# A change to a kernel

A Trainium2 kernel in raw Bass. Each change is traced through the code before it is run; then its result is given, and at the end why.

## The inputs

From the reference program:

~~~python
D_MODEL = 2048
BATCH = 1
SEQ = 256
DEPTH = 1
DEC_BATCH = 8
DEC_SEQ = 8
PAST_LEN = 256
PAGE_SIZE = 128
F32 = jnp.float32
N_META = 16
RMS_EPS = 1e-6
M_H = 4
M_DK = 128
M_DV = 256
M_CHUNK = 64
F_BIAS_INIT = 3.0
A_H = 8
A_DH = 128
IDX_H = 16
IDX_D = 64
TOPK_MAX = 256
Q_BLOCK = 128
REL_BUCKETS = 32
REL_MAX_DIST = 128
PEER_H = 8
PEER_DQ = 256
N_KEYS = 128
N_EXPERTS = N_KEYS * N_KEYS
PEER_TOPK = 16
PEER_BLOCK = 128
IN_SPLITS = (M_H * M_DK, M_H * M_DK, M_H * M_DV, M_H * M_DV, M_H, M_H,
             A_H * A_DH, A_H * A_DH, A_H * A_DH, IDX_H * IDX_D, IDX_D, IDX_H)
P_IN = sum(IN_SPLITS)
MIX = M_H * M_DV + A_H * A_DH
kernel_name = 'mlstm_dsa_peer_hybrid_step'
_drawn_inputs = setup_inputs
def setup_inputs(seed: int = 0) -> dict:
    key = jax.random.key(seed)
    ks = jax.random.split(key, 24)
    n_pages = PAST_LEN // PAGE_SIZE
    n_used = DEC_BATCH * n_pages
    n_pool = n_used + max(1, n_used // 4)
    def nrm(k, shape, s):
        return jax.random.normal(k, shape, F32) * s
    page_table = jax.random.permutation(ks[8], n_pool)[:n_used].reshape(DEC_BATCH, n_pages).astype(jnp.int32)
    return {
        'x_prompt': nrm(ks[0], (BATCH, SEQ, D_MODEL), 1.0),
        'x_sample': nrm(ks[1], (DEC_BATCH, DEC_SEQ, D_MODEL), 1.0),
        'cache_k': nrm(ks[2], (DEPTH, n_pool, PAGE_SIZE, A_H, A_DH), 1.0),
        'cache_v': nrm(ks[3], (DEPTH, n_pool, PAGE_SIZE, A_H, A_DH), 1.0),
        'cache_kidx': nrm(ks[4], (DEPTH, n_pool, PAGE_SIZE, IDX_D), 1.0),
        'state_C': nrm(ks[5], (DEPTH, DEC_BATCH, M_H, M_DK, M_DV), 0.1),
        'state_n': nrm(ks[6], (DEPTH, DEC_BATCH, M_H, M_DK), 0.1),
        'state_m': nrm(ks[7], (DEPTH, DEC_BATCH, M_H), 1.0),
        'page_table': page_table,
        'meta_tokens': nrm(ks[9], (N_META, D_MODEL), 1.0),
        'rel_bias': nrm(ks[10], (REL_BUCKETS, A_H), 0.5),
        'final_norm_g': 1.0 + nrm(ks[11], (D_MODEL,), 0.02),
        'norm1_g': 1.0 + nrm(ks[12], (DEPTH, D_MODEL), 0.02),
        'w_in': nrm(ks[13], (DEPTH, D_MODEL, P_IN), D_MODEL ** -0.5),
        'b_i': nrm(ks[14], (DEPTH, M_H), 0.1),
        'b_f': F_BIAS_INIT + nrm(ks[15], (DEPTH, M_H), 0.1),
        'mh_norm_g': 1.0 + nrm(ks[16], (DEPTH, M_H * M_DV), 0.02),
        'w_out': nrm(ks[17], (DEPTH, MIX, D_MODEL), MIX ** -0.5),
        'norm2_g': 1.0 + nrm(ks[18], (DEPTH, D_MODEL), 0.02),
        'peer_wq': nrm(ks[19], (DEPTH, D_MODEL, PEER_H * PEER_DQ), D_MODEL ** -0.5),
        'peer_k1': nrm(ks[20], (DEPTH, PEER_H, N_KEYS, PEER_DQ // 2), (PEER_DQ // 2) ** -0.5),
        'peer_k2': nrm(ks[21], (DEPTH, PEER_H, N_KEYS, PEER_DQ // 2), (PEER_DQ // 2) ** -0.5),
        'peer_u': nrm(ks[22], (DEPTH, N_EXPERTS, D_MODEL), D_MODEL ** -0.5),
        'peer_v': nrm(ks[23], (DEPTH, N_EXPERTS, D_MODEL), PEER_H ** -0.5),
    }
def setup_inputs(seed=0):
    import zlib
    import numpy as np
    out = dict(_drawn_inputs(seed))
    spreads = {}
    factors = {'final_norm_g': 8.423, 'b_f': 8.0, 'mh_norm_g': 3.107, 'norm2_g': 3.274}
    for name, (base, spread) in spreads.items():
        noise = np.random.default_rng([zlib.crc32(name.encode()), seed]).standard_normal(out[name].shape)
        drawn = base * np.exp(spread * noise) if base else spread * noise
        out[name] = __import__('jax').numpy.asarray(drawn.astype(out[name].dtype))
    for name, factor in factors.items():
        out[name] = (out[name] * factor).astype(out[name].dtype)
    return out
~~~

## The kernel

This version passes the check below. Parts that the changes do not touch are left out, as marked.

~~~python
from contextlib import ExitStack
import numpy as np
import concourse.bass as bass
from concourse import mybir
ALU = mybir.AluOpType
ACT = mybir.ActivationFunctionType
F32 = mybir.dt.float32
I32 = mybir.dt.int32
U32 = mybir.dt.uint32
FR = mybir.dt.float32r
AX_X = mybir.AxisListType.X
P = 128
D = 2048
KC = D // P
META, SEQ, SB, ST = 16, 256, 8, 8
TP = META + SEQ
TS = SB * ST
T = TP + TS
N = SEQ + TS
MH, DK, DV = 4, 128, 256
AH, DH = 8, 128
IH, ID = 16, 64
TOPK_P = 64
PAST, PAGE = 256, 128
TOPK_S = (PAST + ST) // 4
KS = PAST + ST
NK = 128
PH, PK = 8, 16
BUCKETS = 32
EPS = 1e-6
NEG = -1.0e30
GONE = -3.0e38
C_MQ, C_MK, C_MV, C_MO = 0, 512, 1024, 2048
C_IG, C_FG = 3072, 3076
C_AQ, C_AK, C_AV, C_IQ, C_IK, C_IW = 3080, 4104, 5128, 6152, 7176, 7240
J_MQ, J_MK, J_MV, J_MO, J_AQ, J_AK, J_AV, J_IQ = 0, 4, 8, 16, 24, 32, 40, 48
NJ = 56
NAT = [(0, 128), (128, 128), (256, 16), (TP, TS)]
XTILES = [(0, 128), (128, 128), (256, 80)]
NTILES = [(0, 128), (128, 128), (256, 64)]
BTW = 400
RW = 528
NU, NV, ND = 6, 6, 8
LAG = 20
HB = 16
LD = 256
SMALL_LOADS = 11
def bucket_of(rel):
    rel = np.maximum(rel, 0)
    half = BUCKETS // 2
    nf = np.maximum(rel, 1).astype(np.float32)
    scale = np.float32(np.log(128 / half))
    large = half + (np.log(nf / np.float32(half)).astype(np.float32) / scale * np.float32(BUCKETS - half)).astype(np.int32)
    return np.where(rel < half, rel, np.minimum(large, BUCKETS - 1))
def constants():
    p = np.arange(P)
    out = {}
    out["ident"] = np.eye(P)
    out["ones"] = np.ones((P, P))
    out["iota"] = np.tile(np.arange(P), (P, 1))
    s = np.arange(TP)
    out["causal_p"] = np.stack([np.where(s[None] <= META + 128 * i + p[:, None], 0, NEG) for i in range(2)], 1).reshape(P, -1)
    t = META + np.arange(SEQ)
    out["decay_p"] = np.stack([np.where(c + p[:, None] <= t[None], 0, NEG) for c, _ in NAT[:3]], 1).reshape(P, -1)
    r = np.arange(TS)
    same = r[:, None] // ST == r[None] // ST
    out["decay_s"] = np.where(same & (r[:, None] <= r[None]), 0, NEG)
    ks = np.arange(KS)
    out["causal_s"] = np.where(ks[None] <= PAST + (r % ST)[:, None], 0, NEG)
    out["head_row"] = (np.arange(MH)[:, None, None] == np.arange(MH)[None, :, None]).repeat(P, 2).reshape(MH, -1)
    out["spread_h"] = np.arange(IH)[:, None] == (p // ST)[None]
    out["same_t"] = (p % ST)[:, None] == np.tile(np.arange(ST), SB)[None]
    ht = np.arange(AH * ST)
    out["pick_b"] = ((r // ST)[:, None, None] == np.arange(SB)[None, :, None]) & ((r % ST)[:, None, None] == (ht % ST)[None, None])
    out["pick_b"] = out["pick_b"].reshape(TS, -1)
    out["flip"] = np.eye(P)[::-1]
    out["flip_t"] = np.kron(np.eye(AH), np.eye(ST)[::-1])
    out["bucket_hot"] = np.arange(BUCKETS)[:, None] == bucket_of(271 - np.arange(RW))[None]
    at, packed, col = {}, [], 0
    for name, a in out.items():
        at[name] = (col, a.shape)
        packed.append(np.pad(a.astype(np.float32), ((0, P - a.shape[0]), (0, 0))))
        col += a.shape[1]
    return at, np.concatenate(packed, 1)
def plan_jobs():
    jobs = []
    for i in range(3):
        jobs += [("x", i, q) for q in range(KC // 4)]
    jobs += [("gcols",), ("norm1",)]
    jobs += [("gate", 0), ("gate", 1), ("ik",), ("iw",), ("natki",)]
    jobs += [("nat", i, q) for i in range(4) for q in range(7)]
    jobs += [("cols",), ("wcol",), ("n0",), ("bias", 0), ("bias", 1)]
    for h in range(MH):
        jobs += [("mR", h)] + [("mS", h, j) for j in range(3)]
        jobs += [("mN", h, 0), ("mN", h, 1), ("mC", h)]
        jobs += [("mT", h, 0), ("mT", h, 1)]
# ... lines 97 to 120 left out
def build(nc, a, o, consts, const_at):
    JOB = plan_jobs()
    ctx = ExitStack()
    base = 16512
    def at(name, offset, shape, dt=F32):
        return nc.alloc_sbuf_tensor_at(name, shape, dt, offset=base + offset, align_bytes=4)
    def sem(name):
        return ctx.enter_context(nc.semaphore(name))
    U_DR, V_DR = a["peer_u"][0], a["peer_v"][0]
    ROUNDS = [PH * PK, PH * PK, PH * PK // 2]
    FIRST = [0, PH * PK, 2 * PH * PK]
    TOTAL = sum(ROUNDS)
    COLS = [P, P, TS]
    def tail_sync(sp, out, load_weights):
# ... lines 135 to 141 left out
        g = a["final_norm_g"]
        sp.dma_start(gf[:], bass.AP(tensor=g.tensor, offset=g.offset, ap=[[0, P], [1, D]])).then_inc(S["gf_in"], 16)
        for t, (c, w) in enumerate(NTILES):
            sp.wait_ge(S["y_done"], t + 1)
# ... lines 146 to 196 left out
    def tail_scalar(act, link, square_all, root, loop_copy):
        for q in range(4):
            b = take(act, ("k12", q))
            give(nc.scalar.copy(kT12[:, 4 * q:4 * q + 4, :], b[:].rearrange("p (n w) -> p n w", n=4)), ("k12", q))
        act.wait_ge(S["proj_lo"], 2 + 2 * 18)
        act.wait_ge(S["proj_hi"], 2 + 2 * 18)
        square_all(1, h1T, squares2, lambda c: None)
        root(("norm2",), 1, N)
        for k in range(KC):
            act.wait_ge(S["x2_done"], k + 1)
            nc.scalar.copy(x2h[:, k, :], x2[:, k, 0:N]).then_inc(S["x2h_done"], 1)
        loop_copy(3, qqT[:, :, 0:N])
        for i in range(3):
            for q in range(4):
                b = take(act, ("pS", i, q))
                give(nc.scalar.copy(sc[i][:, 4 * q:4 * q + 4, :], b[:].rearrange("p (n w) -> p n w", n=4)), ("pS", i, q))
        for i in range(3):
            for q in range(4):
                b = take(act, ("x2n", i, q))
                give(nc.scalar.copy(x2n[i][:, 512 * q:512 * q + 512], b[:]), ("x2n", i, q))
        def gate_exp(i):
            act.wait_ge(S["best_done"], i + 1)
            nc.scalar.activation(gate[i][:], gate[i][:], ACT.Exp).then_inc(S["gate_exp"], 1)
        def row_scale(t):
            acc, w = bank[4 * (t % 2):4 * (t % 2) + 4], COLS[t]
            act.wait_ge(S["acc_done"], FIRST[t] + ROUNDS[t])
            for d in range(4):
                ins = nc.scalar.activation(ynat[t][0:w, 512 * d:512 * d + 512], acc[d][0:w, :], ACT.Square, accum_out=ssq[0:w, d:d + 1])
            ins.then_inc(S["sums_sq"], 1)
            act.wait_ge(S["sums_ms"], t + 1)
            nc.scalar.activation(ssq[0:w, 0:1], ssq[0:w, 0:1], ACT.Sqrt).then_inc(S["sums_rms"], 1)
        gate_exp(0)
        for t in range(3):
            for h in range(ROUNDS[t] // HB):
                batch = FIRST[t] // HB + h
                cols = slice(HB * h, HB * h + HB)
                act.wait_ge(S["dot_done"], HB * (batch + 1))
                nc.scalar.activation(dots[t % 2][:, cols], dots[t % 2][:, cols], ACT.Gelu).then_inc(S["gelu_done"], 1)
                if t == 0 and h in (1, 4):
                    gate_exp(1 if h == 1 else 2)
                if t and h == 1:
                    row_scale(t - 1)
                act.wait_ge(S["coef_done"], batch + 1)
                for j in range(HB * h, HB * h + HB):
                    r = FIRST[t] + j
                    if r >= ND:
                        act.wait_ge(S["acc_done"], r - ND + 1)
                    src = ident if t < 2 else ident2[:]
                    nc.scalar.activation(diag[r % ND][:, 0:COLS[t]], src, ACT.Copy, scale=coef[t % 2][:, j:j + 1]).then_inc(S["diag_done"], 1)
        row_scale(2)
# ... lines 247 to 266 left out
    def tail_vector(dve, link, mean, loop_copy):
# ... lines 268 to 292 left out
        def candidates(i, k):
            if k % 4 == 0:
                evacuated(dve, ("pS", i, k // 4))
            for r in range(2):
                top = best[:, k, 8 * r:8 * r + 8]
                link(nc.vector.max(top, sc[i][:, k, :]))
                link(nc.vector.max_index(besti[:, k, 8 * r:8 * r + 8], top, sc[i][:, k, :]))
                if r == 0:
                    link(nc.vector.match_replace(sc[i][:, k, :], top, sc[i][:, k, :], GONE))
        def pair_sums(i):
            evacuated(dve, ("pS", 2, 3))
            cview = cand[:].rearrange("p h (k j) -> p h k j", k=PK)
            link(nc.vector.tensor_tensor(cview, rows4(side(best, 0)), cols4(side(best, 1)), ALU.add))
            link(nc.vector.tensor_copy(bestf[:], besti[:]))
        def best_pairs(i, h):
            for r in range(2):
                top = sums[:, h, 8 * r:8 * r + 8]
                link(nc.vector.max(top, cand[:, h, :]))
                link(nc.vector.max_index(pair[:, h, 8 * r:8 * r + 8], top, cand[:, h, :]))
                if r == 0:
                    link(nc.vector.match_replace(cand[:, h, :], top, cand[:, h, :], GONE))
        def places(i):
            nc.vector.tensor_tensor(gate[i][:], sums[:], sums[:, :, 0:1].to_broadcast([P, PH, PK]), ALU.subtract).then_inc(S["best_done"], 1)
            link(nc.vector.tensor_scalar(place[:, 0], pair[:], 4, None, ALU.logical_shift_right))
            link(nc.vector.tensor_scalar(place[:, 1], pair[:], 15, None, ALU.bitwise_and))
            link(nc.vector.tensor_copy(placef[:], place[:]))
        def key_of(n):
            link(nc.vector.tensor_tensor(equal[:], rows4(placef[:, n]), cols4(iota[:, 0:PK].rearrange("p (h k) -> p h k", h=1).to_broadcast([P, PH, PK])), ALU.is_equal))
            link(nc.vector.tensor_tensor(equal[:], equal[:], cols4(side(bestf, n)), ALU.mult))
            link(nc.vector.tensor_reduce(slot[:, n, :].rearrange("p (h k) -> p h k", h=PH), equal[:], AX_X, ALU.add))
# ... lines 323 to 336 left out
        def topk_step(i, u):
            if u < 2 * PH:
                candidates(i, u)
            elif u == 2 * PH:
                pair_sums(i)
            elif u <= 3 * PH:
                best_pairs(i, u - 2 * PH - 1)
            elif u == 3 * PH + 1:
                places(i)
            elif u <= 3 * PH + 3:
                key_of(u - 3 * PH - 2)
        STEPS = 3 * PH + 4
# ... lines 349 to 353 left out
        def coefficients(batch):
            t = 0 if batch < FIRST[1] // HB else 1 if batch < FIRST[2] // HB else 2
            h = batch - FIRST[t] // HB
            cols = slice(HB * h, HB * h + HB)
            weight = gate[t][:].rearrange("p h k -> p (h k)") if t < 2 else gate2[:]
            dve.wait_ge(S["gelu_done"], batch + 1)
            nc.vector.tensor_tensor(coef[t % 2][:, cols], dots[t % 2][:, cols], weight[:, cols], ALU.mult).then_inc(S["coef_done"], 1)
        def row_out(t):
            acc, w = bank[4 * (t % 2):4 * (t % 2) + 4], COLS[t]
            dve.wait_ge(S["sums_sq"], t + 1)
            link(nc.vector.tensor_reduce(gsum[0:w, 0:1], ssq[0:w, 0:4], AX_X, ALU.add))
            nc.vector.tensor_scalar(ssq[0:w, 0:1], gsum[0:w, 0:1], 1.0 / D, EPS, ALU.mult, ALU.add).then_inc(S["sums_ms"], 1)
            dve.wait_ge(S["sums_rms"], t + 1)
            link(nc.vector.reciprocal(gsum[0:w, 1:2], ssq[0:w, 0:1]))
# ... lines 368 to 396 left out
    with ctx:
# ... lines 398 to 402 left out
        small = 7232
        xT = at("xT", 8192, [P, KC, T])
        h1T = xT[:, :, META:T]
        PR = 29696
        CH = T * 4
        projT = at("projT", PR, [P, NJ, T])
        xnat = at("xnat", PR, [P, 3, D])
        WR = PR + NJ * CH
        wring = [at(f"wring{s}", WR + s * 16384, [P, KC, LD]) for s in range(2)]
        xnT = at("xnT", WR + 33024, [P, KC, T])
        mixT = at("mixT", WR + 33024, [P, KC, N])
        NR = WR + 33024 + KC * CH
        mv_nat = at("mv_nat", NR, [P, 4, MH, DV + 1])
        av_nat = at("av_nat", NR + 16448, [P, 4, AH * DH])
        mk_nat = at("mk_nat", NR + 32832, [P, 4, MH * DK])
        squares = [at(f"squares{s}", NR + s * CH, [P, T]) for s in range(2)]
        gate_w = at("gate_w", NR, [P, KC, 8])
        idx_w = at("idx_w", 2048, [P, KC, ID + IH])
        grow = at("grow", NR + 2 * CH + 5632, [56, P])
        WH3 = 187136
        xnh = at("xnh", NR + 512, [P, KC, T], FR)
        xnl = at("xnl", WR + 33024, [P, KC, T], FR)
        wh = {n: [at(f"wh{n}_{s}", o_ + 8192 * s, [P, KC, P], FR) for s in range(2)]
              for n, o_ in ((0, NR + 22016), (3, WH3))}
        wh[1] = wh[0]
        wl = [at(f"wl{s}", WR + s * 16384, [P, KC, LD], FR) for s in range(2)]
        CS = NR + 41024
        c1 = at("c1", CS, [P, const_at["bucket_hot"][0] - NC0])
        def const(name):
            c, shape = const_at[name]
            return c1[0:shape[0], c - NC0:c - NC0 + shape[1]]
# ... lines 434 to 438 left out
        mrow = at("mrow", rows + 3 * CH, [MH, T])
        li = at("li", rows + 4 * CH, [MH, T])
# ... lines 441 to 444 left out
        iwT = at("iwT", rows + 9 * CH, [IH, T])
# ... lines 446 to 453 left out
        bi = at("bi", small, [MH, 1])
        bf = at("bf", small + 4, [MH, 1])
# ... lines 456 to 462 left out
        ML = PR + J_MV * CH
# ... lines 464 to 468 left out
        AV = PR + J_AV * CH
        qz = at("qz", AV, [P, SB * (TS + ST)])
        kwz = at("kwz", AV + 2304, [TS, SB, DK])
        MX = WR + 33024
# ... lines 473 to 485 left out
        SI = PR + 16384
# ... lines 487 to 496 left out
        SW = NR + 16448
# ... lines 498 to 514 left out
        TK = 132096
# ... lines 516 to 522 left out
        QD = WR + 33024
# ... lines 524 to 528 left out
        gate = [at(f"gate{n}", 3584 + 512 * n, [P, PH, PK]) for n in range(3)]
# ... lines 530 to 540 left out
        bank = [ctx.enter_context(nc.psum_tensor(f"bank{i}", [P, 512], F32)) for i in range(8)]
        rb_dram = nc.dram_tensor("rb_dram", (AH, RW), F32).ap()
        bank_free = [sem(f"bank_free{i}") for i in range(8)]
        mm_ready = sem("mm_ready")
        S = {n: sem(n) for n in (
            "const_in", "ki_sent", "v_sent", "m_sent", "nsa_done", "attn_done", "small_in", "x_in",
            "gatew_in", "bhot_in", "bt_in", "act_step", "vec_step", "square", "square_used",
            "rnorm_sqrt", "rnorm_done", "xn_done", "xnh_done", "xnl_done", "w_hi", "w_lo", "w_in0", "w_in1",
            "proj_mm", "proj_lo", "proj_hi", "gates", "gates_ln", "rows_done", "rows_exp", "ones_set",
            "decay_done", "kw_done", "hn", "ssq", "rms", "cout_sent", "c_in0", "c_in1", "c_sent0", "c_sent1",
            "qz_zero", "kwz_done", "natk_sent0", "natk_sent1", "out_sent", "row_sent", "relu_used", "logit_done",
            "exp_done", "prob_done", "iqz_zero", "iqz_done", "kin_in0", "kin_in1", "wz_done", "keepS_done",
            "qpad_zero", "qpad_done", "k_in0", "k_in1", "v_in0", "v_in1", "logitS_done", "expS_done", "probS_done",
# ... lines 554 to 557 left out
        v_in = [sem(f"v_in_{n}") for n in range(NV)]
        def take(eng, key):
            eng.wait_ge(mm_ready, JOB[key] + 1)
            return bank[JOB[key] % 8]
        def give(ins, key):
            return ins.then_inc(bank_free[JOB[key] % 8], 1)
        def evacuated(eng, key):
            eng.wait_ge(bank_free[JOB[key] % 8], JOB[key] // 8 + 1)
        def banks_idle(eng, key, which=range(8)):
            for b in which:
                n = (JOB[key] - b) // 8 + 1
                if n > 0:
                    eng.wait_ge(bank_free[b], n)
# ... lines 571 to 576 left out
        scale_i = float(ID) ** -0.5 * float(IH) ** -0.5
# ... lines 578 to 580 left out
        def _(sp):
            def out(dst, src):
                outs_sent[0] += 1
                sp.dma_start(dst, src).then_inc(S["out_sent"], 16)
            def load_weights(n):
                w, col, iters = w_parts[n]
                with sp.Fori(0, iters) as i:
                    for s in range(2):
                        sp.wait_ge(S["proj_mm"], (i + w_first[n]) * 4 + 2 * (s + 1))
                        src = w.rearrange("(k p) n -> p k n", p=P)[:, :, bass.ds(i * (2 * LD) + (col + LD * s), LD)]
                        sp.dma_start(wring[s][:], src).then_inc(S[f"w_in{s}"], 16)
            sp.dma_start(c0[:], consts[:, 0:NC0]).then_inc(S["const_in"], 16)
            xp, xs, mt = a["x_prompt"][0], a["x_sample"].rearrange("b t d -> (b t) d"), a["meta_tokens"]
# ... lines 594 to 600 left out
            sp.dma_start(grow[48:56, :], a["mh_norm_g"][0].rearrange("(k p) -> k p", p=P)).then_inc(S["small_in"], 16)
            sp.dma_start(c1[:], consts[:, NC0:NC0 + c1.shape[1]]).then_inc(S["small_in"], 16)
            sp.dma_start(bi[:], a["b_i"].rearrange("a h -> h a")).then_inc(S["small_in"], 16)
            sp.dma_start(bf[:], a["b_f"].rearrange("a h -> h a")).then_inc(S["small_in"], 16)
            sp.dma_start(m0[:], a["state_m"][0].rearrange("b h -> h b"), allow_slow_non_contiguous=True).then_inc(S["small_in"], 16)
            sp.dma_start(pages[:], a["page_table"].rearrange("b g -> (b g)").rearrange("(a n) -> a n", a=1)).then_inc(S["small_in"], 16)
            sp.dma_start(nrow[:], a["state_n"][0].rearrange("b h d -> (b h) d")).then_inc(S["small_in"], 16)
            sp.dma_start(relb[:], a["rel_bias"]).then_inc(S["small_in"], 16)
            load_weights(0)
            w = a["w_in"][0].rearrange("(k p) n -> p k n", p=P)
            sp.wait_ge(S["xn_done"], KC)
            sp.dma_start(gate_w[:], w[:, :, C_IG:C_IG + 8]).then_inc(S["gatew_in"], 16)
            sp.dma_start(idx_w[:], w[:, :, C_IK:C_IK + ID + IH]).then_inc(S["gatew_in"], 16)
            load_weights(1)
            evacuated(sp, ("iw",))
            cb = const_at["bucket_hot"][0]
            sp.dma_start(bhot[:], consts[0:BUCKETS, cb:cb + RW]).then_inc(S["bhot_in"], 16)
            def rows_out(name, i, c=None):
                c0_, w_ = NAT[i]
                if i < 3:
                    dst = o[f"{name}_prompt"][0, 0]
                    dst = dst.rearrange("t h d -> t (h d)") if name != "kidx" else dst
                    dst = dst[c0_:c0_ + w_]
                else:
                    dst = o[f"{name}_sample"][0].rearrange("b t h d -> (b t) (h d)") if name != "kidx" \
                        else o[f"{name}_sample"][0].rearrange("b t d -> (b t) d")
                if c is not None:
                    dst = dst[:, c:c + 512]
                return dst
# ... lines 630 to 644 left out
            def load_C(h):
                s = h % 2
                sp.dma_start(C0[s][:, :, 0:DV], a["state_C"][0][:, h].rearrange("b k v -> k b v")).then_inc(S[f"c_in{s}"], 16)
# ... lines 648 to 652 left out
            for h in range(MH):
# ... lines 654 to 656 left out
                if h + 2 < MH:
                    sp.wait_ge(S[f"c_sent{s}"], 16 * (h // 2 + 1))
                    sp.wait_ge(S["nsa_done"], h + 1)
                    load_C(h + 2)
            sp.dma_start(o["m_prompt"][0].rearrange("a h -> h a"), mrow[:, TP - 1:TP], allow_slow_non_contiguous=True).then_inc(S["m_sent"], 16)
            sp.dma_start(o["m_sample"][0].rearrange("b h -> h b"),
                         mrow[:, TP:T].rearrange("h (b t) -> h b t", t=ST)[:, :, ST - 1], allow_slow_non_contiguous=True).then_inc(S["m_sent"], 16)
            evacuated(sp, ("nout",))
            out(o["n_prompt"][0, 0], nrow[0:MH, :])
# ... lines 666 to 670 left out
            src = bass.AP(tensor=rb_dram.tensor, offset=rb_dram.offset, ap=[[1, P], [RW, AH], [1, BTW]])
            sp.dma_start(bt_raw[:], src).then_inc(S["bt_in"], 16)
            for h in range(AH):
                src = bass.AP(tensor=rb_dram.tensor, offset=rb_dram.offset + RW * h + 8, ap=[[1, ST], [1, KS]])
                sp.dma_start(bs_raw[ST * h:ST * h + ST], src).then_inc(S["bt_in"], 16)
            page = [sp.value_load(pages[0:1, n:n + 1], min_val=0, max_val=a["cache_k"].shape[1] - 1) for n in range(2 * SB)]
            for b in range(SB):
# ... lines 678 to 697 left out
        def _(pe):
            def open_bank(key):
                if JOB[key] >= 8:
                    pe.wait_ge(bank_free[JOB[key] % 8], JOB[key] // 8)
                return bank[JOB[key] % 8]
            def close(mm):
                mm.then_inc(mm_ready, 1)
            def flip(out_, in_, rows):
                return pe.transpose(out_, in_, ident[0:rows, 0:rows])
            def norm_sum(key, turn, width, squares_):
                b = open_bank(key)
                for c in range(KC):
                    pe.wait_ge(S["square"], KC * turn + c + 1)
                    mm = pe.matmul(b[:, 0:width], ones, squares_[c % 2][:, 0:width], start=(c == 0), stop=(c == KC - 1))
                    if c < KC - 1:
                        mm.then_inc(S["square_used"], 1)
                close(mm)
            def weight_loop(n, rhs):
                first, iters, width = w_first[n], w_parts[n][2], N if n > 1 else T
                with pe.Fori(0, iters) as i:
                    for s in range(2):
                        if n == 2:
                            pe.wait_ge(S[f"w_in{s}"], (i + (first + 1)) * 16)
                        for c in range(2):
                            dst_ = bank[2 * s + c][:, 0:width]
                            if n != 2:
                                pe.wait_ge(S["w_lo"], i * 4 + (split_from[n] + 2 * s + c + 1))
                            pe.wait_ge(S["proj_lo" if s == 0 else "proj_hi"], (i + first) * 2 + (c + 1))
                            for k in range(KC):
                                if n == 2:
                                    mm = pe.matmul(dst_, wring[s][:, k, c * P:(c + 1) * P], rhs[:, k, :], start=(k == 0), stop=(k == KC - 1))
                                    continue
                                pe.matmul(dst_, wh[n][c][:, k, :], rhs[0][:, k, :], start=(k == 0), stop=False)
                                pe.matmul(dst_, wh[n][c][:, k, :], rhs[1][:, k, :], start=False, stop=False)
                                mm = pe.matmul(dst_, wl[s][:, k, c * P:(c + 1) * P], rhs[0][:, k, :], start=False, stop=(k == KC - 1))
                            mm.then_inc(S["proj_mm"], 1)
            def loop_read(n):
                done = 2 + 2 * (w_first[n] + w_parts[n][2])
                pe.wait_ge(S["proj_lo"], done)
                pe.wait_ge(S["proj_hi"], done)
            pe.sem_inc(S["proj_mm"], 4)
# ... lines 739 to 748 left out
            norm_sum(("norm1",), 0, T, squares)
            banks_idle(pe, ("norm1",), range(4))
            pe.wait_ge(S["xnl_done"], KC)
            weight_loop(0, (xnh, xnl))
            weight_loop(1, (xnh, xnl))
            loop_read(1)
            pe.wait_ge(S["gatew_in"], 32)
            for n in range(2):
                b = open_bank(("gate", n))
                for k in range(KC):
                    pe.matmul(b[0:MH, 0:T], gate_w[:, k, MH * n:MH * n + MH], xnh[:, k, :].bitcast(F32), start=(k == 0), stop=False)
                    mm = pe.matmul(b[0:MH, 0:T], gate_w[:, k, MH * n:MH * n + MH], xnl[:, k, :].bitcast(F32), start=False, stop=(k == KC - 1))
                close(mm)
            b = open_bank(("ik",))
            for e in range(2):
                for k in range(KC):
                    pe.matmul(b[ID * e:ID * e + ID, 0:T], idx_w[:, k, 0:ID], xnh[:, k, :].bitcast(F32), start=(k == 0), stop=False)
                    mm = pe.matmul(b[ID * e:ID * e + ID, 0:T], idx_w[:, k, 0:ID], xnl[:, k, :].bitcast(F32), start=False, stop=(k == KC - 1))
            close(mm)
            b = open_bank(("iw",))
            for k in range(KC):
                pe.matmul(b[0:IH, 0:T], idx_w[:, k, ID:ID + IH], xnh[:, k, :].bitcast(F32), start=(k == 0), stop=False)
                mm = pe.matmul(b[0:IH, 0:T], idx_w[:, k, ID:ID + IH], xnl[:, k, :].bitcast(F32), start=False, stop=(k == KC - 1))
            close(mm)
            b = open_bank(("natki",))
            evacuated(pe, ("ik",))
            for i, (c, w) in enumerate(NAT):
                mm = flip(b[0:w, ID * i:ID * i + ID], ikT[0:ID, c:c + w], ID)
            close(mm)
            for i, (c, w) in enumerate(NAT):
# ... lines 779 to 786 left out
            for j, (c, w) in enumerate(NAT):
                mm = flip(b[0:w, MH * j:MH * j + MH], crow[:, c:c + w], MH)
            for j, (c, w) in enumerate(NTILES):
                mm = flip(b[0:w, 16 + MH * j:16 + MH * j + MH], erow[:, META + c:META + c + w], MH)
            close(mm)
            b = open_bank(("wcol",))
            evacuated(pe, ("iw",))
            for i in range(2):
                mm = flip(b[:, IH * i:IH * i + IH], iwT[:, META + P * i:META + P * i + P], IH)
            close(mm)
            close(flip(open_bank(("n0",))[:, 0:SB * MH], nrow[:], SB * MH))
            pe.wait_ge(S["bhot_in"], 16)
            for n in range(2):
                b = open_bank(("bias", n))
# ... lines 801 to 853 left out
            close(flip(b[0:SB * MH, P:2 * P], nsa[:], P))
            pe.wait_ge(S["bt_in"], 16 * (1 + AH))
            for h in range(AH):
                close(pe.matmul(open_bank(("bt", h))[:, 0:BTW], const("flip"), bt_raw[:, h, :], start=True, stop=True))
# ... lines 858 to 939 left out
        def _(act):
            steps = [0]
            def link(ins):
                steps[0] += 1
                ins.then_inc(S["act_step"], 1)
                act.wait_ge(S["act_step"], steps[0])
            def square_all(turn, src, squares_, ready):
                for c in range(KC):
                    ready(c)
                    if c >= 2:
                        act.wait_ge(S["square_used"], (KC - 1) * turn + c - 1)
                    nc.scalar.activation(squares_[c % 2][:, 0:src.shape[2]], src[:, c, :], ACT.Square).then_inc(S["square"], 1)
            def root(key, turn, width):
                evacuated(act, key)
                nc.scalar.activation(rnorm[:, 0:width], rnorm[:, 0:width], ACT.Sqrt).then_inc(S["rnorm_sqrt"], 1)
            def loop_copy(n, dst):
                first, iters, width = w_first[n], w_parts[n][2], dst.shape[2]
                def high(i, c):
                    if c % 2 == 0:
                        act.wait_ge(S[f"w_in{c // 2}"], (i + (first + 1)) * 16)
                    act.wait_ge(S["proj_mm"], (i + first) * 4 + (c + 3))
                    nc.scalar.copy(wh[n][c % 2][:], wring[c // 2][:, :, P * (c % 2):P * (c % 2) + P]).then_inc(S["w_hi"], 1)
                with act.Fori(0, iters) as i:
                    high(i, 0)
                    high(i, 1)
                    for c in range(2):
                        high(i, 2 + c)
                        act.wait_ge(S["proj_mm"], (i + first) * 4 + (5 + c))
                        nc.scalar.copy(dst[:, bass.ds(i * 4 + c, 1), :], bank[c][:, 0:width].rearrange("p (a t) -> p a t", a=1))\
                            .then_inc(S["proj_lo"], 1)
# ... lines 970 to 974 left out
            def x_ready(c):
                if c % 4 == 0:
                    for i in range(3):
                        evacuated(act, ("x", i, c // 4))
            square_all(0, xT, squares, x_ready)
            root(("norm1",), 0, T)
            for k in range(KC):
                act.wait_ge(S["xn_done"], k + 1)
                nc.scalar.copy(xnh[:, k, :], xnT[:, k, :]).then_inc(S["xnh_done"], 1)
            loop_copy(0, projT[:, 0:J_AQ, :])
            loop_copy(1, projT[:, J_AQ:NJ, :])
            b = take(act, ("ik",))
            give(nc.scalar.copy(ikT[:], b[:, 0:T]), ("ik",))
            b = take(act, ("iw",))
            give(nc.scalar.mul(iwT[:], b[0:IH, 0:T], scale_i), ("iw",))
            act.wait_ge(S["proj_hi"], 2 + 2 * 14)
            link(nc.scalar.activation(projT[:, J_MO:J_MO + 8, :], projT[:, J_MO:J_MO + 8, :], ACT.Sigmoid))
            act.wait_ge(S["gates"], 1)
            link(nc.scalar.activation(tmp[:], tmp[:], ACT.Exp, scale=-1.0))
            nc.scalar.activation(tmp[:], tmp[:], ACT.Ln, bias=1.0).then_inc(S["gates_ln"], 1)
            b = take(act, ("natki",))
# ... lines 996 to 1059 left out
                b = take(act, ("sO", q))
                give(nc.scalar.copy(mixT[:, AH:2 * AH, SEQ + ST * q:SEQ + ST * (q + 1)], b[:, 0:AH * ST].rearrange("p (h t) -> p h t", h=AH)),
                     ("sO", q))
            tail_scalar(act, link, square_all, root, loop_copy)
        @block.gpsimd
        def _(pool):
            evacuated(pool, ("iw",))
            evacuated(pool, ("gcols",))
            nc.gpsimd.memset(mv_nat[:, :, :, DV:DV + 1], 1.0).then_inc(S["ones_set"], 1)
            evacuated(pool, ("nat", 3, 3))
            nc.gpsimd.memset(qz[:], 0.0).then_inc(S["qz_zero"], 1)
            evacuated(pool, ("nout",))
            nc.gpsimd.memset(iqz[:], 0.0)
            nc.gpsimd.memset(wz[:], 0.0).then_inc(S["iqz_zero"], 1)
            pool.wait_ge(S["iqz_done"], 1)
            pool.wait_ge(S["attn_done"], 1)
            nc.gpsimd.memset(qpad[:], 0.0).then_inc(S["qpad_zero"], 1)
            tail_pool(pool)
        @block.vector
        def _(dve):
            steps = [0]
            def link(ins):
                steps[0] += 1
                ins.then_inc(S["vec_step"], 1)
                dve.wait_ge(S["vec_step"], steps[0])
            def mean(key, turn, width):
                b = take(dve, key)
                give(nc.vector.tensor_scalar(rnorm[:, 0:width], b[:, 0:width], 1.0 / D, EPS, ALU.mult, ALU.add), key)
                dve.wait_ge(S["rnorm_sqrt"], turn + 1)
                nc.vector.reciprocal(rnorm[:, 0:width], rnorm[:, 0:width]).then_inc(S["rnorm_done"], 1)
                dve.wait_ge(S["rnorm_done"], turn + 1)
            def loop_copy(n, dst):
                first, iters, width = w_first[n], w_parts[n][2], dst.shape[2]
                def low(i, c):
                    dve.wait_ge(S["w_hi"], i * 4 + (split_from[n] + c + 1))
                    part = slice(P * (c % 2), P * (c % 2) + P)
                    nc.vector.tensor_tensor(wl[c // 2][:, :, part], wring[c // 2][:, :, part], wh[n][c % 2][:].bitcast(F32), ALU.subtract)\
                        .then_inc(S["w_lo"], 1)
                def copy_last(i, c):
                    dve.wait_ge(S["proj_mm"], (i + (first - 1)) * 4 + (5 + c))
                    nc.vector.tensor_copy(dst[:, bass.ds(i * 4 + (c - 4), 1), :], bank[c][:, 0:width].rearrange("p (a t) -> p a t", a=1))\
                        .then_inc(S["proj_hi"], 1)
                for c in range(4):
                    low(0, c)
                with dve.Fori(1, iters) as i:
                    for c in range(4):
                        low(i, c)
                        if c < 2:
                            copy_last(i, 2 + c)
                for c in range(2, 4):
                    copy_last(iters, c)
# ... lines 1111 to 1122 left out
            for c in range(KC):
                nc.vector.scalar_tensor_tensor(xnT[:, c, :], xT[:, c, :], gcol[:, c:c + 1], rnorm[:], ALU.mult, ALU.mult)\
                    .then_inc(S["xn_done"], 1)
            for k in range(KC):
                dve.wait_ge(S["xnh_done"], k + 1)
                nc.vector.tensor_tensor(xnl[:, k, :], xnT[:, k, :], xnh[:, k, :].bitcast(F32), ALU.subtract).then_inc(S["xnl_done"], 1)
            loop_copy(0, projT[:, 0:J_AQ, :])
            loop_copy(1, projT[:, J_AQ:NJ, :])
            b = take(dve, ("gate", 0))
            give(nc.vector.tensor_scalar(li[:], b[0:MH, 0:T], bi[:, 0:1], None, ALU.add), ("gate", 0))
            b = take(dve, ("gate", 1))
            give(nc.vector.tensor_scalar(mrow[:], b[0:MH, 0:T], bf[:, 0:1], None, ALU.add), ("gate", 1))
            evacuated(dve, ("gate", 1))
            link(nc.vector.tensor_scalar(tmp[:], mrow[:], -1.0, None, ALU.mult))
            nc.vector.tensor_tensor(tmp[:], tmp[:], mrow[:], ALU.max).then_inc(S["gates"], 1)
            dve.wait_ge(S["gates_ln"], 1)
            link(nc.vector.scalar_tensor_tensor(lf[:], mrow[:], 0.0, tmp[:], ALU.min, ALU.subtract))
            link(nc.vector.memset(tmp[:], 0.0))
            spans = [(0, TP, 0.0)] + [(TP + ST * q, ST, m0[:, q:q + 1]) for q in range(SB)]
# ... lines 1142 to 1147 left out
            nc.vector.tensor_tensor(wrow[:, TP:T].rearrange("h (b t) -> h b t", t=ST), rrow[:, TP:T].rearrange("h (b t) -> h b t", t=ST),
                                    m0[:].rearrange("h (b a) -> h b a", a=1).to_broadcast([MH, SB, ST]), ALU.add).then_inc(S["rows_done"], 1)
            dve.wait_ge(S["ones_set"], 1)
            for i, (_, w) in enumerate(NAT):
# ... lines 1152 to 1167 left out
            for n in range(2):
                b = take(dve, ("bias", n))
                give(nc.vector.tensor_copy(brow[:, n * (RW // 2):(n + 1) * (RW // 2)], b[0:AH, 0:RW // 2]), ("bias", n))
            def head_output(b, rows_, i, e, turn, key, ht):
                s0, s1, s2 = (st[0:rows_, n + i:n + i + 1] for n in (0, 2, 4))
                link(nc.vector.tensor_scalar(s1, b[0:rows_, DV:DV + 1], -1.0, None, ALU.mult))
# ... lines 1174 to 1178 left out
                link(nc.vector.tensor_tensor_reduce(cout[0:rows_, :], ht[0:rows_, :], ht[0:rows_, :], 1.0, 0.0, ALU.mult, ALU.add, s2))
                nc.vector.tensor_scalar(s2, s2, 1.0 / DV, EPS, ALU.mult, ALU.add).then_inc(S["ssq"], 1)
                dve.wait_ge(S["rms"], turn)
                link(nc.vector.reciprocal(s0, s2))
                nc.vector.tensor_scalar(ht[0:rows_, :], ht[0:rows_, :], s0, None, ALU.mult).then_inc(S["hn"], 1)
            def mix_in(b, h, width, col, key):
                for c in range(2):
                    ins = nc.vector.scalar_tensor_tensor(mixT[:, 2 * h + c, col:col + width], b[:, c * width:(c + 1) * width], gcol[:, 48 + 2 * h + c:49 + 2 * h + c],
                                                         projT[:, J_MO + 2 * h + c, META + col:META + col + width], ALU.mult, ALU.mult)
                give(ins, key)
# ... lines 1189 to 1191 left out
            dve.wait_ge(S["row_sent"], 16)
            dve.wait_ge(S["act_step"], 1)
            mask = const("decay_p")
            for h in range(MH):
# ... lines 1196 to 1317 left out
            link(nc.vector.tensor_scalar(keepS[:], scoreS[:], -2.0e38, NEG, ALU.is_gt, ALU.mult))
            nc.vector.tensor_tensor(keepS[:], keepS[:], const("causal_s"), ALU.add).then_inc(S["keepS_done"], 1)
            dve.wait_ge(S["qpad_zero"], 1)
            for h in range(AH):
                ins = nc.vector.tensor_copy(qpad[:, :, (TS + ST) * h:(TS + ST) * h + ST], projT[:, J_AQ + h, TP:T].rearrange("p (b t) -> p b t", t=ST))
            ins.then_inc(S["qpad_done"], 1)
            for q in range(SB + 1):
                if q < SB:
# ... lines 1326 to 1332 left out
                    link(nc.vector.reciprocal(top8S[:, 0:1], stS[:, 2 + q % 2:3 + q % 2]))
                    nc.vector.tensor_scalar(logitS[q % 2][:], logitS[q % 2][:], top8S[:, 0:1], None, ALU.mult).then_inc(S["probS_done"], 1)
            tail_vector(dve, link, mean, loop_copy)
INS = ["x_prompt", "x_sample", "cache_k", "cache_v", "cache_kidx", "state_C", "state_n", "state_m", "page_table",
       "meta_tokens", "rel_bias", "final_norm_g", "norm1_g", "w_in", "b_i", "b_f", "mh_norm_g", "w_out", "norm2_g",
       "peer_wq", "peer_k1", "peer_k2", "peer_u", "peer_v"]
OUTS = [("y_prompt", (1, SEQ, D)), ("y_sample", (SB, ST, D)),
# ... lines 1340 to 1343 left out
def kernel(**inputs):
# ... lines 1345 to 1347 left out
    arrays, a, o = {}, {}, {}
    for name in INS:
        arrays[f"in_{name}"] = np.ascontiguousarray(inputs[name])
        dt = mybir.dt.from_np(arrays[f"in_{name}"].dtype)
        a[name] = nc.dram_tensor(f"in_{name}", arrays[f"in_{name}"].shape, dt, kind="ExternalInput").ap()
    for name, shape in OUTS:
        o[name] = nc.dram_tensor(f"out_{name}", shape, F32, kind="ExternalOutput").ap()
    const_at, packed = constants()
    arrays["in_constants"] = packed
    consts = nc.dram_tensor("in_constants", packed.shape, F32, kind="ExternalInput").ap()
    build(nc, a, o, consts, const_at)
    r = run_bass_kernel_spmd(nc, [arrays], core_ids=[0])
    return tuple(r.results[0][f"out_{name}"] for name, _ in OUTS)
~~~

## The check

Each version is built for the chip and then run in the instruction-level simulator with its race detector on. The run must end, and the outputs must be finite and agree with the reference within bounds. A version can fail by a data race, a semaphore race, a deadlock, NaN or inf, wrong values, a read of memory that it has not written, or a refusal by the build. The simulator fills memory that was never written with NaN and refuses most reads of bytes that still belong to an earlier tile.

## Change 1, to the kernel above

~~~diff
--- before.py
+++ after.py
@@ -45,6 +45,8 @@
 HB = 16
 LD = 256
 SMALL_LOADS = 11
+SM_W = (128, 80)
+SM = 208
 def bucket_of(rel):
     rel = np.maximum(rel, 0)
     half = BUCKETS // 2
@@ -87,7 +89,7 @@
     for i in range(3):
         jobs += [("x", i, q) for q in range(KC // 4)]
     jobs += [("gcols",), ("norm1",)]
-    jobs += [("gate", 0), ("gate", 1), ("ik",), ("iw",), ("natki",)]
+    jobs += [("ik",), ("gi",), ("natki",)]
     jobs += [("nat", i, q) for i in range(4) for q in range(7)]
     jobs += [("cols",), ("wcol",), ("n0",), ("bias", 0), ("bias", 1)]
     for h in range(MH):
@@ -416,8 +418,6 @@
         av_nat = at("av_nat", NR + 16448, [P, 4, AH * DH])
         mk_nat = at("mk_nat", NR + 32832, [P, 4, MH * DK])
         squares = [at(f"squares{s}", NR + s * CH, [P, T]) for s in range(2)]
-        gate_w = at("gate_w", NR, [P, KC, 8])
-        idx_w = at("idx_w", 2048, [P, KC, ID + IH])
         grow = at("grow", NR + 2 * CH + 5632, [56, P])
         WH3 = 187136
         xnh = at("xnh", NR + 512, [P, KC, T], FR)
@@ -544,7 +544,7 @@
         mm_ready = sem("mm_ready")
         S = {n: sem(n) for n in (
             "const_in", "ki_sent", "v_sent", "m_sent", "nsa_done", "attn_done", "small_in", "x_in",
-            "gatew_in", "bhot_in", "bt_in", "act_step", "vec_step", "square", "square_used",
+            "ws_in", "ws_hi", "ws_lo", "gate_rows", "bhot_in", "bt_in", "act_step", "vec_step", "square", "square_used",
             "rnorm_sqrt", "rnorm_done", "xn_done", "xnh_done", "xnl_done", "w_hi", "w_lo", "w_in0", "w_in1",
             "proj_mm", "proj_lo", "proj_hi", "gates", "gates_ln", "rows_done", "rows_exp", "ones_set",
             "decay_done", "kw_done", "hn", "ssq", "rms", "cout_sent", "c_in0", "c_in1", "c_sent0", "c_sent1",
@@ -607,12 +607,10 @@
             sp.dma_start(nrow[:], a["state_n"][0].rearrange("b h d -> (b h) d")).then_inc(S["small_in"], 16)
             sp.dma_start(relb[:], a["rel_bias"]).then_inc(S["small_in"], 16)
             load_weights(0)
-            w = a["w_in"][0].rearrange("(k p) n -> p k n", p=P)
-            sp.wait_ge(S["xn_done"], KC)
-            sp.dma_start(gate_w[:], w[:, :, C_IG:C_IG + 8]).then_inc(S["gatew_in"], 16)
-            sp.dma_start(idx_w[:], w[:, :, C_IK:C_IK + ID + IH]).then_inc(S["gatew_in"], 16)
             load_weights(1)
-            evacuated(sp, ("iw",))
+            sp.wait_ge(S["proj_mm"], 4 + 4 * 13 + 2)
+            sp.dma_start(wring[0][:, :, 0:SM], a["w_small"].rearrange("(k p) n -> p k n", p=P)).then_inc(S["ws_in"], 16)
+            evacuated(sp, ("gi",))
             cb = const_at["bucket_hot"][0]
             sp.dma_start(bhot[:], consts[0:BUCKETS, cb:cb + RW]).then_inc(S["bhot_in"], 16)
             def rows_out(name, i, c=None):
@@ -752,24 +750,15 @@
             weight_loop(0, (xnh, xnl))
             weight_loop(1, (xnh, xnl))
             loop_read(1)
-            pe.wait_ge(S["gatew_in"], 32)
-            for n in range(2):
-                b = open_bank(("gate", n))
+            for n, key in enumerate((("ik",), ("gi",))):
+                w = SM_W[n]
+                b = open_bank(key)
+                pe.wait_ge(S["ws_lo"], n + 1)
                 for k in range(KC):
-                    pe.matmul(b[0:MH, 0:T], gate_w[:, k, MH * n:MH * n + MH], xnh[:, k, :].bitcast(F32), start=(k == 0), stop=False)
-                    mm = pe.matmul(b[0:MH, 0:T], gate_w[:, k, MH * n:MH * n + MH], xnl[:, k, :].bitcast(F32), start=False, stop=(k == KC - 1))
+                    pe.matmul(b[0:w, 0:T], wh[0][n][:, k, 0:w], xnh[:, k, :], start=(k == 0), stop=False)
+                    pe.matmul(b[0:w, 0:T], wh[0][n][:, k, 0:w], xnl[:, k, :], start=False, stop=False)
+                    mm = pe.matmul(b[0:w, 0:T], wl[0][:, k, P * n:P * n + w], xnh[:, k, :], start=False, stop=(k == KC - 1))
                 close(mm)
-            b = open_bank(("ik",))
-            for e in range(2):
-                for k in range(KC):
-                    pe.matmul(b[ID * e:ID * e + ID, 0:T], idx_w[:, k, 0:ID], xnh[:, k, :].bitcast(F32), start=(k == 0), stop=False)
-                    mm = pe.matmul(b[ID * e:ID * e + ID, 0:T], idx_w[:, k, 0:ID], xnl[:, k, :].bitcast(F32), start=False, stop=(k == KC - 1))
-            close(mm)
-            b = open_bank(("iw",))
-            for k in range(KC):
-                pe.matmul(b[0:IH, 0:T], idx_w[:, k, ID:ID + IH], xnh[:, k, :].bitcast(F32), start=(k == 0), stop=False)
-                mm = pe.matmul(b[0:IH, 0:T], idx_w[:, k, ID:ID + IH], xnl[:, k, :].bitcast(F32), start=False, stop=(k == KC - 1))
-            close(mm)
             b = open_bank(("natki",))
             evacuated(pe, ("ik",))
             for i, (c, w) in enumerate(NAT):
@@ -790,7 +779,7 @@
                 mm = flip(b[0:w, 16 + MH * j:16 + MH * j + MH], erow[:, META + c:META + c + w], MH)
             close(mm)
             b = open_bank(("wcol",))
-            evacuated(pe, ("iw",))
+            evacuated(pe, ("gi",))
             for i in range(2):
                 mm = flip(b[:, IH * i:IH * i + IH], iwT[:, META + P * i:META + P * i + P], IH)
             close(mm)
@@ -983,10 +972,15 @@
                 nc.scalar.copy(xnh[:, k, :], xnT[:, k, :]).then_inc(S["xnh_done"], 1)
             loop_copy(0, projT[:, 0:J_AQ, :])
             loop_copy(1, projT[:, J_AQ:NJ, :])
+            act.wait_ge(S["ws_in"], 16)
+            for n in range(2):
+                act.wait_ge(S["proj_mm"], 4 + 4 * 13 + 3 + n)
+                nc.scalar.copy(wh[0][n][:, :, 0:SM_W[n]], wring[0][:, :, P * n:P * n + SM_W[n]]).then_inc(S["ws_hi"], 1)
             b = take(act, ("ik",))
             give(nc.scalar.copy(ikT[:], b[:, 0:T]), ("ik",))
-            b = take(act, ("iw",))
-            give(nc.scalar.mul(iwT[:], b[0:IH, 0:T], scale_i), ("iw",))
+            b = take(act, ("gi",))
+            act.wait_ge(S["gate_rows"], 1)
+            give(nc.scalar.mul(iwT[:], b[64:64 + IH, 0:T], scale_i), ("gi",))
             act.wait_ge(S["proj_hi"], 2 + 2 * 14)
             link(nc.scalar.activation(projT[:, J_MO:J_MO + 8, :], projT[:, J_MO:J_MO + 8, :], ACT.Sigmoid))
             act.wait_ge(S["gates"], 1)
@@ -1063,7 +1057,7 @@
             tail_scalar(act, link, square_all, root, loop_copy)
         @block.gpsimd
         def _(pool):
-            evacuated(pool, ("iw",))
+            evacuated(pool, ("gi",))
             evacuated(pool, ("gcols",))
             nc.gpsimd.memset(mv_nat[:, :, :, DV:DV + 1], 1.0).then_inc(S["ones_set"], 1)
             evacuated(pool, ("nat", 3, 3))
@@ -1128,11 +1122,14 @@
                 nc.vector.tensor_tensor(xnl[:, k, :], xnT[:, k, :], xnh[:, k, :].bitcast(F32), ALU.subtract).then_inc(S["xnl_done"], 1)
             loop_copy(0, projT[:, 0:J_AQ, :])
             loop_copy(1, projT[:, J_AQ:NJ, :])
-            b = take(dve, ("gate", 0))
-            give(nc.vector.tensor_scalar(li[:], b[0:MH, 0:T], bi[:, 0:1], None, ALU.add), ("gate", 0))
-            b = take(dve, ("gate", 1))
-            give(nc.vector.tensor_scalar(mrow[:], b[0:MH, 0:T], bf[:, 0:1], None, ALU.add), ("gate", 1))
-            evacuated(dve, ("gate", 1))
+            for n in range(2):
+                dve.wait_ge(S["ws_hi"], n + 1)
+                part = slice(P * n, P * n + SM_W[n])
+                nc.vector.tensor_tensor(wl[0][:, :, part], wring[0][:, :, part], wh[0][n][:, :, 0:SM_W[n]].bitcast(F32), ALU.subtract).then_inc(S["ws_lo"], 1)
+            b = take(dve, ("gi",))
+            nc.vector.tensor_scalar(li[:], b[0:MH, 0:T], bi[:, 0:1], None, ALU.add)
+            nc.vector.tensor_scalar(mrow[:], b[32:32 + MH, 0:T], bf[:, 0:1], None, ALU.add).then_inc(S["gate_rows"], 1)
+            dve.wait_ge(S["gate_rows"], 1)
             link(nc.vector.tensor_scalar(tmp[:], mrow[:], -1.0, None, ALU.mult))
             nc.vector.tensor_tensor(tmp[:], tmp[:], mrow[:], ALU.max).then_inc(S["gates"], 1)
             dve.wait_ge(S["gates_ln"], 1)
@@ -1352,6 +1349,14 @@
         a[name] = nc.dram_tensor(f"in_{name}", arrays[f"in_{name}"].shape, dt, kind="ExternalInput").ap()
     for name, shape in OUTS:
         o[name] = nc.dram_tensor(f"out_{name}", shape, F32, kind="ExternalOutput").ap()
+    w = arrays["in_w_in"][0]
+    small = np.zeros((D, SM), w.dtype)
+    small[:, 0:ID] = small[:, ID:2 * ID] = w[:, C_IK:C_IK + ID]
+    small[:, P:P + MH] = w[:, C_IG:C_IG + MH]
+    small[:, P + 32:P + 32 + MH] = w[:, C_FG:C_FG + MH]
+    small[:, P + 64:P + 64 + IH] = w[:, C_IW:C_IW + IH]
+    arrays["in_w_small"] = small
+    a["w_small"] = nc.dram_tensor("in_w_small", small.shape, F32, kind="ExternalInput").ap()
     const_at, packed = constants()
     arrays["in_constants"] = packed
     consts = nc.dram_tensor("in_constants", packed.shape, F32, kind="ExternalInput").ap()
~~~

### Trace

**1. Hunks in order.**
- Constants `SM_W = (128, 80)` and `SM = 208` are added.
- `plan_jobs`: the five jobs gate0, gate1, ik, iw, natki become ik, gi, natki, so every later job number drops by 2.
- Buffers `gate_w` and `idx_w` are removed.
- Semaphores: `gatew_in` goes; `ws_in`, `ws_hi`, `ws_lo`, `gate_rows` come.
- SP: the two small loads and the `xn_done` wait go. A load into `wring[0][:, :, 0:SM]` comes after `load_weights(1)`.
- PE: ik and gi become split products over `wh[0]`, `wl[0]`, `xnh`, `xnl`. wcol waits on gi.
- ACT: copies into `wh[0][n]`; `iwT` is read from `b[64:80]`.
- Pool: waits on gi.
- DVE: subtractions into `wl[0]`; `li` and `mrow` are read from one bank.
- Host: array `in_w_small` is added.

**2. Job numbers and banks.** The x jobs are 0..11, gcols 12, norm1 13. So ik = 14 (bank 6), gi = 15 (bank 7), natki = 16 (bank 0). `open_bank(("ik",))` waits `bank_free[6] >= 1` (job 6), and gi waits `bank_free[7] >= 1` (job 7). natki waits `bank_free[0] >= 2` (jobs 0 and 8). The weight loop uses banks 0..3 directly, and `loop_read(1)` waits for proj_lo and proj_hi at 2+2*14 = 30 before any of these jobs. Each job still gets one `give`: both are on ACT. Nat jobs 22 and 23 need ik and gi freed, and neither needs a nat job first.

**3. Do later jobs depend on fixed banks?** `take`, `give`, `evacuated`, `banks_idle` and `open_bank` all compute from `JOB`. norm2 may now fall in another bank. Its first matmul waits `square`, and ACT issues those squares only after proj_lo and proj_hi reach 38, so loop 2's banks have been read. The tail_tensor guards for `acc` are left out.

**4. Is `wring[0]` free when the small DMA writes?** `wl[0]` and `wring[0]` both lie at WR. Loops 0 and 1 have 6 and 8 iterations (24 and 32 chunks, 4 each), 14 in all. `proj_mm` starts at 4. The first iteration raises it to 8, the seventh (index 6) to 32, and index 13 gives 57, 58, 59, 60. SP waits 4+52+2 = 58, which is s=0, c=1 of the last iteration, the last reader of `wl[0]`. PE had waited `w_lo` for it, DVE had waited `w_hi`, so ACT's and DVE's reads of `wring[0]` are behind it. The Trainium skill's tensor-engine page says MATMULs complete in program order, so 58 also covers the earlier ones.

**5. Is `wh[0][n]` free?** `wh[1] = wh[0]`. `wh[0][0]` is last read by s=1, c=0, count 59; `wh[0][1]` by s=1, c=1, count 60. ACT waits `4 + 4 * 13 + 3 + n`, that is 59 then 60, after `ws_in >= 16`, the single DMA's full count. Exact.

**6. Subtractions.** DVE waits `ws_hi` n+1, then reads `wring[0][part]` and `wh[0][n]`, and writes `wl[0][part]` in place over the same elements. For n=0 it writes columns 0..127 while ACT may read columns 128..207: disjoint bytes. For n=1 ACT's read is finished. PE waits `ws_lo` n+1 before each job. Every column PE reads (0:128, then 128:208; `wh[0][1]` 0:80) has been written by then.

**7. Can the chain deadlock?** SP needs PE at 58. ACT needs the DMA and 60. DVE needs ACT. PE's loop_read needs the loop copies, which precede the new code on both ACT and DVE. PE then needs ws_lo 1 and 2. ACT's `take(("ik",))` follows both wh copies, so ws_hi 2 does not depend on ik. ACT waits `gate_rows`, which DVE raises after `take(("gi",))`. There is no cycle.

**8. Later overwriting of WR.** `load_weights(2)` would wait only for 58 on its first trip, a count already met. Could it overwrite `wl[0]` under the gi matmuls? SP runs `evacuated(sp, ("gi",))` straight after the small DMA. That needs ACT's give on gi, hence the last gi matmul. Any later SP load is behind it.

**9. Removed waits.** The `xn_done` wait on SP protected `idx_w`/`gate_w`, which are gone. Loop 1's loads wait on `proj_mm`. `bhot` comes after gi, which implies xn_done. Pool's memset of `mv_nat`, over `xnh` at NR+512, waits gi freed, and PE's in-order completion covers ik. av_nat and mk_nat overlap `wh[0]` at NR+22016..NR+38400; nat evacuations wait `mm_ready` past gi.

**10. Does an early row write hit live operands?** `li`, `mrow` and `iwT` are written after gi closes. `ikT` is written after ik alone, while gi still reads `wh[0][1]`, `wl[0]`, `xnh` and `xnl`. `xnh` and `xnl` were live at that point before as well; `wh` and `wl` are newly live. The address of `ikT` is left out. Nothing printed places `ikT`. This stays open, without a shown conflict.

**11. The gi bank.** DVE reads rows 0:4 and 32:36, then ACT reads 64:80 after `gate_rows >= 1`. The increment sits on the `mrow` instruction, behind `li` on a strict FIFO engine. So ACT and DVE never share bank 7 at once, and the bank is released only after all three reads. `dve.wait_ge(S["gate_rows"], 1)` also fences the `mrow` read that follows.

**12. Legality.** Each read starts on a quadrant (0, 32, 64), has one PSUM tensor input, and writes fp32 to SBUF. The pointer scalars `bi`, `bf` are SBUF [4,1]. The output `b[0:80, 0:336]` is 1344 bytes, one bank. Stationary and moving operands are all float32r. The skill states no minimum width; w=80 is narrower than the loops' 128. `start` is only on the first of the three products at k=0, `stop` on the third at k=15.

**13. Host layout.** Columns 0:64 and 64:128 both hold the ik weights, matching the old e=0,1 copies; `ikT[:]` takes all 128 rows. P+0 holds IG, P+32 FG, P+64 IW; the end is 128+80 = 208. The remainder is zero, and rows 80..127 of bank 7 are not read.

**14. Accuracy.** Previously the weight was full fp32 against xnh+xnl. Now wh·xnh + wh·xnl + wl·xnh drops only wl·xnl, a second-order residue. The iq projection in loop 1 already uses this split, so scores gain a comparable error. A top-k near-tie could flip, but this is small.

**15. Stale names.** All printed uses of gate, iw, gatew_in, gate_w and idx_w have been changed. Unprinted lines cannot be checked.

**16. Weighing.** No certain fault was found. The riskiest new access is the DMA into `wring[0]` over `wl[0]`, closed by `sp.wait_ge(S["proj_mm"], 4 + 4 * 13 + 2)`, with `evacuated(sp, ("gi",))` guarding the other end. The remaining doubts are the address of `ikT` and the shifted banks in unseen code. The forecast is that it passes.

Verdict before the run: it passes the check (chance of passing: 80 in 100).

### Result

The version passed the check. It also gave the right result on a Trainium2 chip.

## Why change 1 passed

A near version failed with a data race:

~~~text
PsumBankConflict: PSUM bank conflict (core 0): PE WRITE(bank7) and the earlier DVE READ(bank7) both use PSUM bank 7, partitions 0-31, and nothing orders them: the earlier instruction is DVE instruction #128 and engine PE is only synchronized with DVE instructions through #127.
Prior Instruction I-9804 : DVE TensorScalarPtr wait:S[mm_ready]>=16 out=[dt.float32@li_80_set:[[336, 4], [1, 336]]] in=[dt.float32@bank7_set:[[512, 4], [1, 336]], dt.float32@bi_93_set:[[1, 4], [1, 1]]] op0=AluOpType.add reverse0=False op1=AluOpType.bypass reverse1=False apply_transpose=False is_tensor_scalar_addr=False is_scalar_tensor_tensor=False is_tensor_tensor_scan=False negate_second_output=False 
[cut]
~~~

From that version to this one:

~~~diff
--- before.py
+++ after.py
@@ -980,4 +980,5 @@
             give(nc.scalar.copy(ikT[:], b[:, 0:T]), ("ik",))
             b = take(act, ("gi",))
+            act.wait_ge(S["gate_rows"], 1)
             give(nc.scalar.mul(iwT[:], b[64:64 + IH, 0:T], scale_i), ("gi",))
             act.wait_ge(S["proj_hi"], 2 + 2 * 14)
~~~

The easiest place to break is the release of bank 7. `("gi",)` is job 15, and three reads share its bank. DVE reads `b[0:MH, 0:T]` and `b[32:32 + MH, 0:T]`; ACT reads `b[64:64 + IH, 0:T]`. The only `give` is ACT's. `act.wait_ge(S["gate_rows"], 1)` makes that release follow DVE's `mrow` read, which sits behind the `li` read on a strict FIFO queue. The next user of bank 7 is job 23, `("nat", 0, 6)`. Its `open_bank` waits only for `bank_free[7]` to reach 2: job 7's give, then gi's.

The near version lacks that one wait. ACT could then give the bank while DVE was still reading. The message names DVE instruction #128, with `mm_ready>=16` (15 + 1), `bank7_set` and `bi_93_set`: the `li` read. PE was synchronized only through #127. The PE write is not named; it is likely job 23.

The rule, in the message and the PSUM page, is that two engines' accesses to one bank and quadrant must be ordered. The code's rule is that one `give` frees the bank, so it must follow every reader. The replaced code had one reader and one give for each gate bank.

The trace in hindsight. The forecast was right. Step 11 decided it: it found that "the bank is released only after all three reads", and the near version's run confirms what happens without that wait. Recounted: gi is job 15 on bank 7; the small load waits for 58 and ACT for 59 and 60; `load_weights(2)` starts at 14*4+2 = 58. Step 16 ranked the load into `wring[0]` as the riskiest access, but the near run points at the release of bank 7.

Step 10 left the address of `ikT` open, step 3 the unprinted `acc` guards, step 14 a top-k flip and step 15 the unprinted names. The simulator pass settles these for this check, and the separate chip result was right too.

To carry over. When several PSUM outputs are merged into one bank read by two engines but freed by a single semaphore increment, check that the increment waits for the other engine's last read. Find the bank's next writer and the count it waits for.
